# A change to a kernel

A Trainium2 kernel in Tile. Each change is traced through the code before it is run; then its result is given, and at the end why.

## The inputs

From the reference program:

~~~python
D_MODEL = 1024
BATCH = 1
SEQ = 256
DEPTH = 2
N_HEADS = 16
HEAD_DIM = D_MODEL // N_HEADS
D_FF = 4 * D_MODEL
N_A_LAYERS = DEPTH // 2
N_B_LAYERS = DEPTH - N_A_LAYERS
MOBA_BLOCK = 256
MOBA_TOPK = 3
MOBA_Q_CHUNK = 16
FOX_Q_BLOCK = 128
RMS_EPS = 1e-6
NEG_INF = -1e30
DEPTH_2 = 1
EXPAND = 2
D_MIX = EXPAND * D_MODEL
D_SSD = D_MIX // 2
D_MLA = D_MIX - D_SSD
SSD_HEAD_DIM = 64
SSD_HEADS = D_SSD // SSD_HEAD_DIM
SSD_GROUPS = 2
SSD_HPG = SSD_HEADS // SSD_GROUPS
SSD_STATE = 128
CONV_WIDTH = 4
CHUNK = 128
MLA_HEADS = 8
QK_NOPE = 64
QK_ROPE = 32
QK_DIM = QK_NOPE + QK_ROPE
V_HEAD = D_MLA // MLA_HEADS
Q_LORA = 384
KV_LORA = 256
ROPE_THETA = 10000.0
Q_BLOCK = 128
D_FF_2 = 2816
N_MOD = 9
EPS = 1e-6
D_CONV = D_SSD + 2 * SSD_GROUPS * SSD_STATE
IN_WIDTHS = (D_SSD, D_SSD, SSD_GROUPS * SSD_STATE, SSD_GROUPS * SSD_STATE,
             SSD_HEADS, Q_LORA, KV_LORA, QK_ROPE)
D_IN_PROJ = sum(IN_WIDTHS)
IN_SPLITS = tuple(int(v) for v in np.cumsum(IN_WIDTHS)[:-1])
def setup_inputs(seed=0):
    out = dict(first_inputs(seed))
    for name, value in second_inputs(seed + 1).items():
        if name != "x":
            out[name + "_2"] = value
    return out
def setup_inputs(seed=0):
    import zlib
    import numpy as np
    out = dict(_drawn_inputs(seed))
    spreads = {}
    factors = {'attn_norm': 8.0,
     'kv_norm': 8.0,
     'mlp_norm': 3.275,
     'final_norm': 2.708,
     'conv_b_2': 7.442,
     'd_skip_2': 7.442,
     'ssd_norm_w_2': 3.302,
     'q_norm_w_2': 8.0,
     'kv_norm_w_2': 3.142,
     'mla_norm_w_2': 3.257,
     'norm_ffn2_2': 3.438}
    for name, (base, spread) in spreads.items():
        noise = np.random.default_rng([zlib.crc32(name.encode()), seed]).standard_normal(out[name].shape)
        drawn = base * np.exp(spread * noise) if base else spread * noise
        out[name] = __import__('jax').numpy.asarray(drawn.astype(out[name].dtype))
    for name, factor in factors.items():
        out[name] = (out[name] * factor).astype(out[name].dtype)
    return out
~~~

## The kernel

This version passes the check below. Parts that the changes do not touch are left out, as marked.

~~~python
import math
from contextlib import ExitStack
import concourse.bass as bass
import concourse.tile as tile
from concourse import mybir
from concourse._compat import with_exitstack
from concourse.bass_isa import ReduceOp
F32 = mybir.dt.float32
F32R = mybir.dt.float32r
I32 = mybir.dt.int32
AF = mybir.ActivationFunctionType
OP = mybir.AluOpType
AX = mybir.AxisListType
S = 256
D = 1024
H = 16
NEG = -1e30
EPS = 1e-6
TP = 128
F2 = 2816
D_CONV = 1536
INV_FREQ = [10000.0 ** (-i / 16.0) for i in range(16)]
@with_exitstack
def kernel_body(ctx: ExitStack, tc: tile.TileContext, a: dict, out: bass.AP):
    nc = tc.nc
    PE, ACT, DVE, POOL = nc.tensor, nc.scalar, nc.vector, nc.gpsimd
    def pool(name, bufs, **kw):
        return ctx.enter_context(tc.tile_pool(name=name, bufs=bufs, **kw))
    WB, RB = 5, 5
    const = pool("const", 1)
    rawp = pool("rawp", RB)
    whp = pool("whp", WB)
    res = pool("res", 1)
    b4 = pool("b4", 6)
    s2 = pool("s2", 3)
    adap = pool("adap", 2)
    tiny = pool("tiny", 24)
    trp = pool("trp", 4)
    cbp = pool("cbp", 3)
    dram = pool("dram", 1, space=bass.MemoryType.DRAM)
    psa = pool("psa", 4, space=bass.MemoryType.PSUM)
    psm = pool("psm", 4, space=bass.MemoryType.PSUM)
    ctx.enter_context(tc.manual_schedule())
    def acc_ps(shape=(TP, 512)):
        return psa.tile(list(shape), F32, tag="acc", name="acc")
    def mm_ps(shape=(TP, 512)):
        return psm.tile(list(shape), F32, tag="mm", name="mm")
    BUFS = {"x": 4, "q": 12, "m": 10, "ra": 3, "rb": 6, "pr": 3, "pT": 4, "gm": 3, "rr": 1}
    def sb(tag, shape=(TP, 512), dt=F32, name=None):
        return s2.tile(list(shape), dt, tag=tag, name=name or tag, bufs=BUFS[tag])
    def big(shape=(TP, D), name="b"):
        return b4.tile(list(shape), F32, tag="b", name=name)
    def tt(shape, name="t", dt=F32):
        return tiny.tile(list(shape), dt, tag="t", name=name)
    def f(ap):
        return ap.bitcast(F32)
    def tok(t):
        return slice(t * TP, (t + 1) * TP)
    def cols(s):
        return slice(s * 512, (s + 1) * 512)
    sides = []
    def start(gen):
        s = [gen, 1]
        sides.append(s)
        return s
    def advance(s):
        try:
            s[1] = next(s[0]) or 1
        except StopIteration:
            sides.remove(s)
    def tick():
        for s in list(sides):
            s[1] -= 1
            if s[1] <= 0:
                advance(s)
    def finish(*some):
        while any(s in sides for s in some):
            for s in some:
                if s in sides:
                    advance(s)
    plan = []
    ready = {}
    at = {"dma": 0, "prep": 0, "live": 0}
    ada_order = [(None, j, half, kk) for j in range(9) for half in range(2) for kk in range(4)]
    mixed = {"rate": 0.0, "due": 0.0}
    def slab(w, r0, nk, c0, n, gain=None, m=None):
        m = m or max(1, 1024 // n)
        got = []
        for k in range(0, nk, m):
            j = min(m, nk - k)
            plan.append((w, r0 + k * TP, j, c0, n, None if gain is None else gain[k:k + j]))
            got.append(len(plan) - 1)
            mixed["due"] += mixed["rate"]
            if mixed["due"] >= 1 and ada_order:
                mixed["due"] -= 1
                plan.append(ada_order.pop(0))
        return got
    def load_ahead():
        while at["dma"] < min(len(plan), at["prep"] + RB):
            e = plan[at["dma"]]
            if e[0] is None:
                j, half, kk = e[1:]
                raw = rawp.tile([TP, 2, 512], F32, tag="raw", name="raw")
                src = a["w_ada_2"][0, kk * 256:(kk + 1) * 256, j * D + half * 512:j * D + half * 512 + 512]
            else:
                w, r, m, c0, n, _ = e
                raw = rawp.tile([TP, m, n], F32, tag="raw", name="raw")
                src = w[r:r + m * TP, c0:c0 + n]
            nc.sync.dma_start(raw, src.rearrange("(k p) f -> p k f", p=TP))
            ready[at["dma"]] = raw
            at["dma"] += 1
    def prepare():
        i = at["prep"]
        raw, e = ready.pop(i), plan[i]
        at["prep"] += 1
        if e[0] is None:
            ada_step(raw, *e[1:])
            return
        m, n, gain = e[2], e[4], e[5]
        hi = whp.tile([TP, m, n], F32R, tag="wh", name="wh")
        lo = whp.tile([TP, m, n], F32R, tag="wl", name="wl")
        if gain is None:
            ACT.copy(hi, raw)
            DVE.tensor_tensor(lo, raw, f(hi), op=OP.subtract)
        else:
            for k in range(m):
# ... lines 127 to 129 left out
        ready[i] = [(hi[:, k], lo[:, k]) for k in range(m)]
        at["live"] += 1
    def feed():
        load_ahead()
        while at["prep"] < len(plan) and at["live"] < WB:
            prepare()
            load_ahead()
    def take(i):
        feed()
        return ready[i]
    def done(i):
        ready.pop(i)
        at["live"] -= 1
    def by_t(xT, t):
        return [(x[0][:, j, tok(t)], x[1][:, j, tok(t)]) for x in xT for j in range(4)]
    def part(p, xs, ws, first, last):
        for n, ((xh, xl), (wh, wl)) in enumerate(zip(xs, ws)):
            PE.matmul(p, lhsT=xh, rhs=wh, start=first and n == 0, stop=False)
            PE.matmul(p, lhsT=xh, rhs=wl, start=False, stop=False)
            PE.matmul(p, lhsT=xl, rhs=wh, start=False, stop=last and n == len(ws) - 1)
    def by_token(idx, xs, ps, first=True, last=True, token_first=False, after=None, before=None):
        at_k = [sum(plan[i][2] for i in idx[:n]) for n in range(len(idx))]
        order = [(n, t) for t in range(2) for n in range(len(idx))] if token_first else \
            [(n, t) for n in range(len(idx)) for t in range(2)]
        for n, t in order:
            if before is not None:
                before(t, at_k[n])
            ws = take(idx[n])
            part(ps[t], xs(t)[at_k[n]:at_k[n] + len(ws)], ws, first and n == 0, last and n == len(idx) - 1)
            if t == 1:
                done(idx[n])
            if after is not None and n == len(idx) - 1:
                after(t)
            tick()
    def by_feature(idx, xT, ps, before=None):
        k = 0
        for i in idx:
            if before is not None:
                before(k)
            for wh, wl in take(i):
                xh, xl = (z[:, k % 4, :] for z in xT[k // 4])
                for n in range(2 * len(ps)):
                    c = slice(n * TP, (n + 1) * TP)
                    o = ps[n // 2][:, n % 2, :]
                    PE.matmul(o, lhsT=wh[:, c], rhs=xh, start=k == 0 and n % 2 == 0, stop=False)
                    PE.matmul(o, lhsT=wh[:, c], rhs=xl, start=False, stop=False)
                    PE.matmul(o, lhsT=wl[:, c], rhs=xh, start=False, stop=k == 7 and n % 2 == 1)
                k += 1
                if k % 2:
# ... lines 179 to 181 left out
    def pair(tag, shape=(TP, 512)):
        return sb(tag, shape, F32R, tag + "h"), sb(tag, shape, F32R, tag + "l")
    def split(hi, lo, src):
        ACT.copy(hi, src)
        DVE.tensor_tensor(lo, src, f(hi), op=OP.subtract)
    def transposed_into(hi, lo, blocks):
        p = mm_ps((TP, len(blocks), TP))
        for j, b in enumerate(blocks):
            PE.transpose(p[:, j, :], b, ident)
        split(hi, lo, p)
    def blocks(x, n=4):
        return [x[:, k * TP:(k + 1) * TP] for k in range(n)]
    def transposed(bl, tag):
        hi, lo = pair(tag, (TP, len(bl), TP))
        transposed_into(hi, lo, bl)
        return [(hi[:, j, :], lo[:, j, :]) for j in range(len(bl))]
    def new_xT():
        return [pair("x", (TP, 4, S)) for _ in range(2)]
    def into_xT(xT, t, s, bl):
        if not xT:
            xT += new_xT()
        hi, lo = xT[s]
        transposed_into(hi[:, :, tok(t)], lo[:, :, tok(t)], bl)
    def hidden_part(q):
        hi, lo = pair("m", (TP, 2, S))
        split(hi, lo, q)
        return [(hi[:, j, :], lo[:, j, :]) for j in range(2)]
    def by_block(hT):
        return lambda t: [(x[:, tok(t)], y[:, tok(t)]) for x, y in hT]
    def square_sum(ss, i, x, n):
        junk = sb("ra", name="junk")
        ACT.activation(out=junk[:, 0:x.shape[1]], in_=x, func=AF.Square, scale=n ** -0.5, accum_out=ss[:, i:i + 1])
    def mean_square(parts, n, eps=EPS):
        ss = tt((TP, 2), "ss")
        for i, x in enumerate(parts):
            square_sum(ss, i, x, n)
        return total(ss, len(parts), eps)
    def total(ss, n, eps):
        v = tt((TP, 1), "v")
        if n == 2:
            DVE.tensor_scalar(v, ss[:, 0:1], ss[:, 1:2], eps, op0=OP.add, op1=OP.add)
        else:
            DVE.tensor_scalar(v, ss[:, 0:1], eps, None, op0=OP.add)
        return v
    def rsqrt(v):
        y = tt((TP, 1), "y")
        POOL.tensor_tensor(y, v, minus_half, op=OP.pow)
        return y
    def halves(x):
        return [x[:, 0:512], x[:, 512:1024]]
    def row_bc(src, n, dst, queue=None):
        (queue or nc.gpsimd).dma_start(dst, src.unsqueeze(0).to_broadcast([TP, n]))
        return dst
    def log1p_of(e, shape):
# ... lines 236 to 244 left out
            DVE.scalar_tensor_tensor(out=r, in0=r, scalar=1.0 / c, in1=q, op0=OP.add, op1=OP.mult)
        DVE.scalar_tensor_tensor(out=r, in0=r, scalar=1.0, in1=z, op0=OP.add, op1=OP.mult)
        DVE.tensor_scalar(r, r, 2.0, None, op0=OP.mult)
        return r
    ident = const.tile([TP, TP], F32)
    POOL.memset(ident, 0.0)
    POOL.affine_select(out=ident, in_=ident, pattern=[[-1, TP]], compare_op=OP.not_equal,
                       fill=1.0, base=0, channel_multiplier=1)
    minus_half = const.tile([TP, 1], F32)
    POOL.memset(minus_half, -0.5)
    h = [res.tile([TP, D], F32, name=f"h{t}") for t in range(2)]
    def columns(n, parts, queue):
        rows = sb("ra", (TP, TP), name="rows")
        r = 0
        for src in parts:
            m = src.shape[0]
            queue.dma_start(rows[r:r + m, :], src)
            r += m
        c = const.tile([TP, n], F32, name=f"cols{n}")
        p = mm_ps((TP, n))
        PE.transpose(p, rows[0:n, :], ident[0:n, 0:n])
        DVE.tensor_copy(c, p)
        return c
    def col_list(c, i, n):
        return [c[:, i + k:i + k + 1] for k in range(n)]
    cols0 = columns(16, [a["attn_norm"].rearrange("l (k p) -> (l k) p", p=TP)], nc.scalar)
    for t in range(2):
        nc.sync.dma_start(h[t], a["x"][0, tok(t), :])
    g_attn = [col_list(cols0, 0, 8), col_list(cols0, 8, 8)]
    cols1 = const.tile([TP, 24], F32)
    cols2 = const.tile([TP, 89], F32)
    g_mlp = [col_list(cols1, 0, 8), col_list(cols1, 8, 8)]
    g_kv = col_list(cols1, 16, 8)
    def plan_attention(qkv, w_o):
        ids = {}
        for g in range(2):
            for n in ((2, 0, 1) if g == 0 else (0, 1, 2)):
                w, c0, gain = qkv[n]
                ids["qkv"[n], g] = slab(w, 0, 8, c0 + g * 512, 512, gain)
        for g in range(2):
            for s in range(2):
                ids["o", g, s] = slab(w_o, g * 512, 4, s * 512, 512)
        return ids
    def plan_hidden(ups, w_down, cuts, rate):
        up, down = [], []
        for j in range(len(cuts) + 1):
            mixed["rate"] = rate if 0 < j < len(cuts) - 1 else 0.0
            if j < len(cuts):
                c0, n = cuts[j]
                up.append([slab(w, 0, 8, c0, n, g, m=2 if n == 512 else 4) for w, g in ups])
            if j > 0:
                c0, n = cuts[j - 1]
                down.append([slab(w_down, c0, n // TP, s * 512, 512) for s in range(2)])
        mixed.update(rate=0.0, due=0.0)
        return up, down
    MLP_CUTS = [(j * 512, 512) for j in range(8)]
    FFN_CUTS = [(0, 512), (2560, 256)] + [(j * 512, 512) for j in range(1, 5)]
    wq = a["moba_w_qkv"][0]
    w_in, w_out = a["w_in_2"][0], a["w_out_2"][0]
    A0 = plan_attention([(wq, n * D, g_attn[0]) for n in range(3)], a["w_o"][0])
    M0 = plan_hidden([(a["w_up"][0], g_mlp[0])], a["w_down"][0], MLP_CUTS, 0.5)
    A1 = plan_attention([(a["fox_w_q"][0], 0, g_attn[1]), (a["w_kv"], 0, g_kv), (a["w_kv"], D, g_kv)], a["w_o"][1])
    M1 = plan_hidden([(a["w_up"][1], g_mlp[1])], a["w_down"][1], MLP_CUTS, 0.5)
    F1 = plan_hidden([(a["ffn1_w_gate_2"][0], None), (a["ffn1_w_up_2"][0], None)], a["ffn1_w_down_2"][0], FFN_CUTS,
                     0.75)
    X = {"dt": slab(w_in, 0, 8, 2560, 400), "ckv": slab(w_in, 0, 8, 2960, 288, m=2),
         "bc": slab(w_in, 0, 8, D + 1024, 512)}
    for hf in range(2):
        X["uq", hf] = slab(a["w_uq_2"][0], 0, 3, hf * 384, 384, col_list(cols2, 60, 3))
        for q in range(2):
            X["ukv", hf, q] = slab(a["w_ukv_2"][0], 0, 2, hf * 768 + q * 384, 384, col_list(cols2, 63, 2))
    for g in range(2):
        X["xs", g] = slab(w_in, 0, 8, D + g * 512, 512)
    for g in range(2):
        X["z", g] = slab(w_in, 0, 8, g * 512, 512)
    for n, (r0, c) in enumerate(((D, 73), (D + 512, 77), (0, 65), (512, 69))):
        for s in range(2):
            X["out", n, s] = slab(w_out, r0, 4, s * 512, 512, col_list(cols2, c, 4))
    F2 = plan_hidden([(a["ffn2_w_gate_2"][0], None), (a["ffn2_w_up_2"][0], None)], a["ffn2_w_down_2"][0], FFN_CUTS,
                     0.0)
    load_ahead()
    ones = const.tile([TP, TP], F32)
    POOL.memset(ones, 1.0)
    upper = const.tile([TP, TP], F32)
    POOL.affine_select(out=upper, in_=ones, pattern=[[1, TP]], compare_op=OP.is_ge,
                       fill=0.0, base=0, channel_multiplier=-1)
    after = const.tile([TP, TP], F32)
    POOL.affine_select(out=after, in_=ones, pattern=[[-1, TP]], compare_op=OP.is_gt,
                       fill=0.0, base=0, channel_multiplier=1)
    dist = const.tile([TP, S], F32)
    POOL.iota(dist, pattern=[[-1, S]], base=TP, channel_multiplier=1, allow_small_or_imprecise_dtypes=True)
    POOL.affine_select(out=dist, in_=dist, pattern=[[-1, S]], compare_op=OP.is_ge, fill=1e32,
                       base=TP, channel_multiplier=1)
    mask = const.tile([TP, S], F32)
    POOL.memset(mask, 0.0)
    POOL.affine_select(out=mask, in_=mask, pattern=[[-1, S]], compare_op=OP.is_ge, fill=NEG,
                       base=TP, channel_multiplier=1)
    ada = {}
    def ada_step(raw, j, half, kk):
        if kk == 0:
            if half == 0:
                ada[j] = dram.tile([1, D], F32, name=f"mod{j}")
            acc = adap.tile([TP, 512], F32, tag="ada", name="ada")
            POOL.memset(acc, 0.0)
            nc.gpsimd.dma_start(acc[0:1, :], a["b_ada_2"][:, j * D + half * 512:j * D + half * 512 + 512])
            ada["acc"] = acc
        acc = ada["acc"]
        for i in range(2):
            k = 2 * kk + i
            DVE.scalar_tensor_tensor(out=acc, in0=raw[:, i, :], scalar=c_act[:, k:k + 1], in1=acc,
                                     op0=OP.mult, op1=OP.add)
        if kk == 3:
            POOL.partition_all_reduce(acc, acc, TP, ReduceOp.add)
            row = acc[0:1, :]
            if j in (2, 8):
                POOL.tensor_scalar(row, row, 0.5, None, op0=OP.mult)
            nc.gpsimd.dma_start(ada[j][:, cols(half)], row)
    norm2 = [a["norm_ffn1_2"][0], a["norm_mix_2"][0], a["norm_ffn2_2"][0]]
    def modulation(j):
        m = big(name="mod")
        nc.gpsimd.dma_start(m, ada[j].to_broadcast([TP, D]))
        if j % 3 == 1:
            g = row_bc(norm2[j // 3], D, big(name="gn"))
            POOL.tensor_scalar(m, m, 1.0, None, op0=OP.add)
            POOL.tensor_tensor(m, m, g, op=OP.mult)
        return m
    def attention(halves_, scores, biased, values, put, ready_v=lambda: True, spacing=2):
        sc, ex, pT = {}, {}, {}
        waiting = []
        n = len(halves_)
        for s in range(n + 1):
            if waiting and ready_v():
                give(waiting.pop(0), halves_, pT, values, put)
            if s >= 1:
                t, nh = halves_[s - 1][:2]
                pr, sm = ex.pop(s - 1)
                p = mm_ps((TP, nh * (t + 1), TP))
                for i in range(nh):
                    for kb in range(t + 1):
                        PE.transpose(p[:, i * (t + 1) + kb, :], pr[:, i, kb * TP:(kb + 1) * TP], ident)
                o = sb("pT", (TP, nh * (t + 1), TP))
                ACT.copy(o, p)
# ... lines 387 to 390 left out
            if s < n:
# ... lines 392 to 394 left out
                pr = sb("pr", (TP, nh, (t + 1) * TP))
                scale = biased(s, pr, sc.pop(s))
                m = tt((TP, nh), "m")
                DVE.tensor_reduce(out=m, in_=pr, axis=AX.X, op=OP.max, negate=True)
# ... lines 399 to 405 left out
            yield spacing
        while waiting:
            if ready_v():
                give(waiting.pop(0), halves_, pT, values, put)
            yield 1
    def give(i, halves_, pT, values, put):
        t, nh = halves_[i][:2]
        o_T, rs = pT.pop(i)
        vs = values(i)
        n = vs[0][0].shape[1]
        o = mm_ps((TP, nh, n))
        for j in range(nh):
            for kb in range(t + 1):
                PE.matmul(o[:, j, :], lhsT=o_T[:, j * (t + 1) + kb, :], rhs=vs[j][kb], start=kb == 0, stop=kb == t)
        put(i, o, rs)
    HALVES = [(0, 4, 0, 0), (0, 4, 0, 1), (1, 2, 0, 0), (1, 2, 0, 1), (1, 2, 4, 0), (1, 2, 4, 1)]
    def heads_attention(g, q, k, v, bias, mixT):
        mix = [None, None]
        def head(i, j):
            return HALVES[i][2] + HALVES[i][3] + 2 * j
        def scores(i):
            t, nh, h0, half = HALVES[i]
            got = [mm_ps((TP, nh, (t + 1) * TP)) for _ in range(2)]
            for j in range(nh):
                blk, b = divmod(h0 // 2 + j, 2)
                for e in range(2):
                    r = slice(64 * e, 64 * e + 64)
                    PE.matmul(got[e][:, j, :], lhsT=q[blk][r, b, tok(t)], rhs=k[blk][r, b, 0:(t + 1) * TP],
                              start=True, stop=True)
            return {i: got[0], i + 1: got[1]}
# ... lines 436 to 448 left out
        def values(i):
            t, nh = HALVES[i][:2]
            return [[v[kb][:, head(i, j) * 64:(head(i, j) + 1) * 64] for kb in range(t + 1)] for j in range(nh)]
        def put(i, o, rs):
            t, nh, h0, e = HALVES[i]
            if mix[t] is None:
                mix[t] = sb("rb", (TP, 8, 64), name="mix")
            DVE.tensor_tensor(mix[t][:, h0 + e:h0 + 2 * nh:2, :], o, rs.unsqueeze(2).to_broadcast([TP, nh, 64]),
                              op=OP.mult)
        def run():
            yield from attention(HALVES, scores, biased, values, put, lambda: len(v) == 2, 3 if g == 0 else 2)
            for t in range(2):
                mixT[t] += transposed(blocks(mix[t].rearrange("p a b -> p (a b)")), "m")
                yield 1
        return run()
    def attention_layer(layer, ids, xT, vs, chains, next_chain):
        rstd, rrow = [], []
        def before(t, k):
            finish(chains[t][k // 4])
        def roots():
# ... lines 469 to 478 left out
            for t in range(2):
                PE.transpose(p[:, tok(t)], ys[t], ident)
            r = sb("rr", (TP, S), name="rrow")
            ACT.copy(r, p)
            rrow.append(r)
        def values(g, v):
            ps = [acc_ps() for _ in range(2)]
            rt = []
            def before0(t, k):
                if g == 0:
                    before(t, k)
                    if t == 1 and k == 4:
                        rt.append(start(roots()))
            def evacuate(t):
                if g == 0 and t == 0:
                    return
                for u in (range(2) if g == 0 else (t,)):
                    if g == 0 and u == 0:
                        finish(*rt)
                    o = sb("q", name="vtok")
                    ACT.mul(o, ps[u], rstd[u])
                    v.append(o)
            by_token(ids["v", g], lambda t: by_t(xT, t), ps, before=before0, after=evacuate)
        def queries(n, g):
            ps = [acc_ps((TP, 2, S)) for _ in range(2)]
            by_feature(ids[n, g], xT, ps)
            got = []
            for p in ps:
                o = sb("q", (TP, 2, S), name=n + "T")
                DVE.tensor_tensor(o, p, rrow[0].unsqueeze(1).to_broadcast([TP, 2, S]), op=OP.mult)
                got.append(o)
            return got
# ... lines 511 to 526 left out
        finish(chain0)
        acc = [[acc_ps() for _ in range(2)] for _ in range(2)]
        for s in range(2):
            by_token(ids["o", 0, s], lambda t: mixT[0][t], [acc[t][s] for t in range(2)], last=False)
        finish(chain1)
        def update(t, s):
            DVE.tensor_tensor(h[t][:, cols(s)], acc[t][s], h[t][:, cols(s)], op=OP.add)
            next_chain(t, s)
        token_first([ids["o", 1, s] for s in range(2)], lambda t: mixT[1][t], acc, False, update, True)
    def token_first(ids, xs, acc, first, update, by_half=False):
        for t, s in ((0, 0), (1, 0), (0, 1), (1, 1)) if by_half else ((0, 0), (0, 1), (1, 0), (1, 1)):
            n = 0
            for i in ids[s]:
                ws = take(i)
                part(acc[t][s], xs(t)[n:n + len(ws)], ws, first and n == 0, i == ids[s][-1])
                n += len(ws)
                if t == 1:
                    done(i)
                if i == ids[s][-1]:
                    update(t, s)
                tick()
    def raw_chain(xT, ss, vs):
        chains = [[None, None], [None, None]]
        def chain(t, s):
            if s == 0:
                ss[t] = tt((TP, 2), "ss")
            square_sum(ss[t], s, h[t][:, cols(s)], D)
            yield 1
            into_xT(xT, t, s, blocks(h[t][:, cols(s)]))
            if s == 1:
                vs[t].append(total(ss[t], 2, EPS))
        def go(t, s):
            chains[t][s] = start(chain(t, s))
        return chains, go
    def residual_chain():
        xT, vs = [], [[], []]
        chains, go = raw_chain(xT, [None, None], vs)
        return xT, vs, chains, go
    def hidden(plans, cuts, up, update, by_half=False):
        acc = [[None, None], [None, None]]
        made = None
        ups, downs = plans
        for j in range(len(cuts) + 1):
            new = up(j, ups[j]) if j < len(cuts) else None
            if j == 1:
                acc = [[acc_ps() for _ in range(2)] for _ in range(2)]
            if 0 < j < len(cuts):
                for s in range(2):
                    by_token(downs[j - 1][s], by_block(made), [acc[t][s] for t in range(2)], first=j == 1, last=False)
            elif j == len(cuts):
                token_first(downs[j - 1], by_block(made), acc, False, lambda t, s: update(t, s, acc[t][s]),
                            by_half)
            made = new
    def mlp(layer, plans, xT, vs, chains, next_chain, between=lambda j: None, by_half=True):
        r2 = [None, None]
# ... lines 582 to 584 left out
            def before(k):
                if j == 0:
                    finish(chains[0][k // 4], chains[1][k // 4])
# ... lines 588 to 600 left out
        def update(t, s, p):
            DVE.scalar_tensor_tensor(out=h[t][:, cols(s)], in0=p, scalar=r2[t], in1=h[t][:, cols(s)],
                                     op0=OP.mult, op1=OP.add)
            next_chain(t, s)
        hidden(plans, MLP_CUTS, up, update, by_half)
    def forget_bias(xT, rstd, bias):
# ... lines 607 to 617 left out
        for t in range(2):
            PE.transpose(p[:, t, :], fT[:, tok(t)], ident[0:H, 0:H])
        for t in range(2):
            DVE.scalar_tensor_tensor(out=y[:, t, :], in0=p[:, t, :], scalar=rstd[t], in1=bf_bc,
                                     op0=OP.mult, op1=OP.add)
        e = tt((TP, 2, H), "fe")
        DVE.scalar_tensor_tensor(out=e, in0=y, scalar=-1.0, in1=y, op0=OP.mult, op1=OP.min)
        ACT.activation(out=e, in_=e, func=AF.Exp)
        yield 1
        l1 = log1p_of(e, (TP, 2, H))
        lf = tt((TP, 2, H), "lf")
        DVE.scalar_tensor_tensor(out=lf, in0=y, scalar=0.0, in1=l1, op0=OP.min, op1=OP.subtract)
        yield 2
        p = mm_ps((TP, 2, H))
# ... lines 632 to 635 left out
        c = const.tile([TP, 2, H], F32, name="c")
# ... lines 637 to 639 left out
        for t in range(2):
            PE.transpose(p[:, tok(t)], c[:, t, :], ident)
        cT = sb("ra", (H, S), name="cT")
        ACT.mul(cT, p, -1.0)
        cd = dram.tile([H, S], F32, name="cd")
        nc.gpsimd.dma_start(cd, cT)
        x1s = []
        for r in range(0, H, 4):
            x1 = big((TP, 4, S), "fb1")
            nc.gpsimd.dma_start(x1, cd[r:r + 4, :].unsqueeze(0).to_broadcast([TP, 4, S]))
            x1s.append(x1)
        yield 4
        def build(g):
            x0 = big((TP, 8, TP), "fb0")
            bias[0].append(x0)
            bias[1].extend(x1s[2 * g:2 * g + 2])
            for q in range(2):
                x1 = x1s[2 * g + q]
                r = 8 * g + 4 * q
                for i in range(4):
                    DVE.scalar_tensor_tensor(out=x0[:, 4 * q + i, :], in0=x1[:, i, 0:TP],
                                             scalar=c[:, 0, r + i:r + i + 1], in1=mask[:, TP:S],
                                             op0=OP.add, op1=OP.add)
                    DVE.scalar_tensor_tensor(out=x1[:, i, :], in0=x1[:, i, :], scalar=c[:, 1, r + i:r + i + 1],
                                             in1=mask, op0=OP.add, op1=OP.add)
                    if i % 2:
                        yield 1
        yield from build(0)
        bias.append(start(build(1)))
    const_tiles = {n: const.tile([TP, H], F32, name=n) for n in ("bf_bc", "dtb_bc", "a_bc", "ds_bc")}
    bf_bc, dtb_bc, a_bc, ds_bc = const_tiles.values()
    c_act = const.tile([TP, 8], F32)
    sin = const.tile([TP, 2, 16], F32)
    cos = const.tile([TP, 2, 16], F32)
    wf = [const.tile([TP, 8, H], F32R, name=n) for n in ("wfh", "wfl")]
    def fill_columns(c, parts):
        rows = sb("rb", (TP, TP), name="rows")
        r = 0
        for src in parts:
            m = src.shape[0]
            nc.gpsimd.dma_start(rows[r:r + m, :], src)
            r += m
        yield 4
        p = mm_ps((TP, r))
        PE.transpose(p, rows[0:r, :], ident[0:r, 0:r])
        DVE.tensor_copy(c, p)
    def setup():
        by_row = [a["conv_w_2"][0].rearrange("w (k p) -> (w k) p", p=TP)] + \
            [a[n][0].rearrange("(k p) -> k p", p=TP)
             for n in ("conv_b_2", "q_norm_w_2", "kv_norm_w_2", "ssd_norm_w_2", "mla_norm_w_2", "c_2")]
        yield from fill_columns(cols1, [a["mlp_norm"].rearrange("l (k p) -> (l k) p", p=TP),
                                        a["kv_norm"].rearrange("(k p) -> k p", p=TP)])
        raw = sb("rb", (TP, 8, H), name="wf")
        nc.gpsimd.dma_start(raw, a["w_f"].rearrange("(k p) f -> p k f", p=TP))
        for n, t in (("b_f", bf_bc), ("dt_bias_2", dtb_bc), ("a_log_2", a_bc), ("d_skip_2", ds_bc)):
            row_bc(a[n] if n == "b_f" else a[n][0], H, t)
        pos_i = tt((TP, 2), "pos_i", I32)
        nc.gpsimd.dma_start(pos_i, a["positions_2"].rearrange("o (t p) -> p (o t)", p=TP))
        POOL.tensor_tensor(raw, raw, cols1[:, 16:24].unsqueeze(2).to_broadcast([TP, 8, H]), op=OP.mult)
        POOL.tensor_copy(wf[0], raw)
        POOL.tensor_tensor(wf[1], raw, f(wf[0]), op=OP.subtract)
        yield from fill_columns(cols2, by_row)
        POOL.tensor_scalar(cols2[:, 0:60], cols2[:, 0:60], 0.5, None, op0=OP.mult)
        pos = tt((TP, 2), "pos")
        POOL.tensor_copy(pos, pos_i)
        freq = tt((TP, 16), "freq")
        for i in range(16):
            POOL.memset(freq[:, i:i + 1], INV_FREQ[i])
        ang = tt((TP, 2, 16), "ang")
        turns = tt((TP, 2, 16), "turns")
        DVE.tensor_tensor(ang, pos.unsqueeze(2).to_broadcast([TP, 2, 16]),
                          freq.unsqueeze(1).to_broadcast([TP, 2, 16]), op=OP.mult)
        DVE.tensor_scalar(turns, ang, 1.0 / (2 * math.pi), 12582912.0, op0=OP.mult, op1=OP.add)
        DVE.tensor_scalar(turns, turns, 12582912.0, None, op0=OP.subtract)
        p1, p2 = 6.28125, 2029.0 / 2 ** 20
        for c in (p1, p2, 2 * math.pi - p1 - p2):
            DVE.scalar_tensor_tensor(out=ang, in0=turns, scalar=-c, in1=ang, op0=OP.mult, op1=OP.add)
        DVE.tensor_scalar(ang, ang, 3.1415925, -3.1415925, op0=OP.min, op1=OP.max)
        yield 1
        ACT.activation(out=c_act, in_=cols2[:, 81:89], func=AF.Silu)
        ACT.activation(out=sin, in_=ang, func=AF.Sin)
        DVE.scalar_tensor_tensor(out=ang, in0=ang, scalar=-1.0, in1=ang, op0=OP.mult, op1=OP.max)
        DVE.tensor_scalar(ang, ang, -1.0, math.pi / 2, op0=OP.mult, op1=OP.add)
        ACT.activation(out=cos, in_=ang, func=AF.Sin)
        ACT.activation(out=a_bc, in_=a_bc, func=AF.Exp)
    def modulated(xT, t, src, r, shift, gain):
        ys = []
        for s in range(2):
            y = sb("rb", name="hn")
            DVE.scalar_tensor_tensor(out=y, in0=src[s], scalar=r, in1=gain[:, cols(s)], op0=OP.mult, op1=OP.mult)
            ys.append(y)
        for s in range(2):
            DVE.tensor_tensor(ys[s], ys[s], shift[:, cols(s)], op=OP.add)
        yield 1
        for s in range(2):
            into_xT(xT, t, s, blocks(ys[s]))
    def add_gated(acc, t, s, gate):
        y = sb("ra", name="gated")
        DVE.tensor_tensor(y, acc, gate[:, cols(s)], op=OP.mult)
        DVE.tensor_tensor(h[t][:, cols(s)], h[t][:, cols(s)], y, op=OP.add)
    def norm_chain(shift, gain):
        xT, ss, chains = [], [None, None], [None, None]
        def rest(t):
            yield 1
            r = rsqrt(total(ss[t], 2, EPS))
            yield 1
            yield from modulated(xT, t, halves(h[t]), r, shift, gain)
        def go(t, s):
            if s == 0:
                ss[t] = tt((TP, 2), "ss")
            square_sum(ss[t], s, h[t][:, cols(s)], D)
            if s == 1:
                chains[t] = start(rest(t))
        return xT, chains, go
    def two_norms_chain(fin, shift, gain):
        xT, ss, su, u, chains = [], [None, None], [None, None], [[], []], [None, None]
        def rest(t):
            yield 1
            v, w = total(ss[t], 2, EPS), total(su[t], 2, 0.0)
            DVE.scalar_tensor_tensor(out=w, in0=v, scalar=EPS, in1=w, op0=OP.mult, op1=OP.add)
            rr, r = rsqrt(w), rsqrt(v)
            yield 1
            yield from modulated(xT, t, u[t], rr, shift, gain)
            for s in range(2):
                DVE.tensor_scalar(h[t][:, cols(s)], u[t][s], r, None, op0=OP.mult)
        def go(t, s):
            if s == 0:
                ss[t], su[t] = tt((TP, 2), "ss"), tt((TP, 2), "su")
            y = sb("rb", name="u")
            DVE.tensor_tensor(y, h[t][:, cols(s)], fin[:, cols(s)], op=OP.mult)
            square_sum(ss[t], s, h[t][:, cols(s)], D)
            square_sum(su[t], s, y, D)
            u[t].append(y)
            if s == 1:
                chains[t] = start(rest(t))
        return xT, chains, go
    def ffn(plans, xT, chains, gate, next_chain, between):
        pending = []
        def first_up(ids):
            parts = [pair("m", (TP, 2, S)) for _ in range(2)]
            sg = []
            def gates(t):
                x = sb("ra", name="sg")
                ACT.activation(out=x, in_=ps[t], func=AF.Silu)
                sg.append(x)
            def chain(t, q):
                yield 1
                for i, (hi, lo) in enumerate(parts):
                    transposed_into(hi[:, :, tok(t)], lo[:, :, tok(t)], blocks(q)[2 * i:2 * i + 2])
            def products(t):
                q = sb("rb", name="gu")
                DVE.tensor_tensor(q, sg[t], ps[t], op=OP.mult)
                pending.append(start(chain(t, q)))
# ... lines 793 to 819 left out
        def update(t, s, p):
            add_gated(p, t, s, gate() if callable(gate) else gate)
            next_chain(t, s)
        hidden(plans, FFN_CUTS, up, update)
    def rope(dst, src, t, n):
        c, s = (x[:, t, :].unsqueeze(1).to_broadcast([TP, n, 16]) for x in (cos, sin))
        u1, u2 = src[:, :, 0:16], src[:, :, 16:32]
        m = [trp.tile([TP, n, 16], F32, tag="tr", name="tr") for _ in range(4)]
        for o, u, w in ((m[0], u1, c), (m[1], u2, s), (m[2], u2, c), (m[3], u1, s)):
            DVE.tensor_tensor(o, u, w, op=OP.mult)
        DVE.tensor_tensor(dst[:, :, 0:16], m[0], m[1], op=OP.subtract)
        DVE.tensor_tensor(dst[:, :, 16:32], m[2], m[3], op=OP.add)
    def head_T(x, name):
        p = mm_ps((TP, 4, TP))
        for i in range(4):
            PE.transpose(p[0:96, i, :], x[:, i, :], ident)
        o = sb("q", (TP, 4, TP), name=name)
        ACT.copy(o[0:96], p[0:96])
        return o
    def mixer(xT, chains, gate, next_chain, between):
        kern = [col_list(cols2, w * 12, 12) for w in range(4)]
        kbias = col_list(cols2, 48, 12)
        dtr = keep.tile([TP, 2, H], F32, name="dtr")
        dt = keep.tile([TP, 2, H], F32, name="dt")
        dA = keep.tile([TP, 2, H], F32, name="dA")
        decay = keep.tile([TP, H], F32, name="decay")
        ea = keep.tile([TP, H], F32, name="ea")
        kr = [keep.tile([TP, 32], F32, name=f"kr{t}") for t in range(2)]
        cqT, ckT, rq, rk = [[], []], [[], []], [None, None], [None, None]
        latent = []
        def steps():
            e = tt((TP, 2, H), "dte")
            DVE.scalar_tensor_tensor(out=e, in0=dtr, scalar=-1.0, in1=dtr, op0=OP.mult, op1=OP.min)
            ACT.activation(out=e, in_=e, func=AF.Exp)
            yield 2
# ... lines 855 to 864 left out
        def latent_chain(x, n, dst, r, t, eps_n):
            ss = tt((TP, 2), "ss")
            square_sum(ss, 0, x[:, 0:eps_n], eps_n)
            yield 1
            r[t] = rsqrt(total(ss, 1, EPS))
            dst[t] += transposed(blocks(x, n), "m")
        def queries(t):
            DVE.tensor_tensor(dtr[:, t, :], ps1[t][:, 0:H], dtb_bc, op=OP.add)
            x = sb("rb", (TP, 384), name="cq")
            ACT.copy(x, ps1[t][:, H:400])
            latent.append(start(latent_chain(x, 3, cqT, rq, t, 384)))
            if t == 1:
                latent.append(start(steps()))
        def keys(t):
            x = sb("rb", (TP, 288), name="ckv")
            ACT.copy(x, ps2[t])
            latent.append(start(latent_chain(x, 2, ckT, rk, t, 256)))
            rope(kr[t].unsqueeze(1), x[:, 256:288].unsqueeze(1), t, 1)
# ... lines 883 to 905 left out
        def by_head(x):
            return x.rearrange("p (h d) -> p h d", d=64)
        def inputs(g, ps):
# ... lines 909 to 911 left out
            for t in range(2):
                p = mm_ps((TP, 4, TP))
                for c in range(4):
                    PE.transpose(p[:, c, :], xf[c // 2][:, c % 2, tok(t)], ident)
                x, y = sb("m", name="xs"), sb("m", name="xdt")
                ACT.copy(x, p.rearrange("p a b -> p (a b)"))
                for o, w in ((y, dt[:, t, 8 * g:8 * g + 8]), (x, ds_bc[:, 8 * g:8 * g + 8])):
                    POOL.tensor_tensor(by_head(o), by_head(x), w.unsqueeze(2).to_broadcast([TP, 8, 64]), op=OP.mult)
                xs_tok[t][g], xdt[t][g] = x, y
                yield 1
# ... lines 922 to 927 left out
        def query_heads(x, t):
            rope(x[:, :, 64:96], x[:, :, 64:96], t, 4)
            yield 1
            qT[t].append(head_T(x, "qT"))
        def key_heads(x, t):
            POOL.tensor_copy(x[:, :, 64:96], kr[t].unsqueeze(1).to_broadcast([TP, 4, 32]))
            yield 1
            kT[t].append(head_T(x, "kT"))
        for hf in range(2):
            ps = [mm_ps((TP, 4, 96)) for _ in range(2)]
            def q_out(t):
                x = sb("rb", (TP, 4, 96), name="qtok")
                ACT.mul(x, ps[t], rq[t])
                heads.append(start(query_heads(x, t)))
# ... lines 942 to 946 left out
                def kv_out(t):
                    ACT.mul(ktok[t][:, 2 * q:2 * q + 2, 0:64], ps[t][:, :, 0:64], rk[t])
                    ACT.mul(vt[t][:, 2 * q:2 * q + 2, :], ps[t][:, :, 64:192], rk[t])
                    if q == 1:
                        heads.append(start(key_heads(ktok[t], t)))
                        v[t].append(vt[t])
# ... lines 953 to 957 left out
        def scores(i):
            t, nh, g = halves_[i]
            p = mm_ps((TP, nh, (t + 1) * TP))
            for j in range(nh):
                hf, hd = divmod(g + j, 4)
                for kb in range(t + 1):
                    PE.matmul(p[:, j, tok(kb)], lhsT=qT[t][hf][0:96, hd, :], rhs=kT[kb][hf][0:96, hd, :],
                              start=True, stop=True)
            return {i: p}
        def biased(i, pr, sc):
            t, nh, g = halves_[i]
            mk = (mask[:, TP:S] if t == 0 else mask).unsqueeze(1).to_broadcast([TP, nh, (t + 1) * TP])
            DVE.tensor_tensor(pr, sc, mk, op=OP.add)
            return 1.0 / math.sqrt(96.0)
        def values(i):
            t, nh, g = halves_[i]
            return [[v[kb][(g + j) // 4][:, (g + j) % 4, :] for kb in range(t + 1)] for j in range(nh)]
        def put(i, o, rs):
            t, nh, g = halves_[i]
            DVE.tensor_tensor(ym[t][:, g * TP:(g + nh) * TP].rearrange("p (h d) -> p h d", d=TP), o,
                              rs.unsqueeze(2).to_broadcast([TP, nh, TP]), op=OP.mult)
        def latent_attention():
            yield from attention(halves_, scores, biased, values, put)
            ss = [tt((TP, 2), "ss") for _ in range(2)]
            for t in range(2):
                for s in range(2):
                    square_sum(ss[t], s, ym[t][:, cols(s)], D)
            yield 1
            r = [rsqrt(total(ss[t], 2, EPS)) for t in range(2)]
            yield 1
            for t in range(2):
                for s in range(2):
                    ACT.mul(ym[t][:, cols(s)], ym[t][:, cols(s)], r[t])
            yield 1
            for s in range(2):
                for t in range(2):
                    ymT[t] += transposed(blocks(ym[t][:, cols(s)]), "q")
                    yield 1
        ps = [acc_ps((TP, 2, S)) for _ in range(2)]
# ... lines 997 to 1003 left out
        def ssd(g):
            hs = slice(8 * g, 8 * g + 8)
            p = mm_ps((TP, TP))
            PE.transpose(p, bT[:, g, 0:TP], ident)
            bt = cbp.tile([TP, TP], F32, tag="cb", name="bt")
            ACT.copy(bt, p)
            xd = sb("rb", name="xdd")
            POOL.tensor_tensor(by_head(xd), by_head(xdt[0][g]), decay[:, hs].unsqueeze(2).to_broadcast([TP, 8, 64]),
                               op=OP.mult)
            cb = []
            for t in range(2):
                p = mm_ps((TP, TP))
                PE.matmul(p, lhsT=bT[:, g, tok(t)], rhs=cT[:, g, tok(t)], start=True, stop=True)
                x = cbp.tile([TP, TP], F32, tag="cb", name="cb")
                DVE.tensor_tensor(x, p, upper, op=OP.mult)
# ... lines 1019 to 1021 left out
            prev = None
            for s in range(len(units) + 2):
                if s < len(units):
                    t, b = units[s]
                    h0 = 8 * g + 4 * b
                    m = sb("gm", (TP, 4, TP))
                    POOL.tensor_tensor(m, after.unsqueeze(1).to_broadcast([TP, 4, TP]),
                                       dA[:, t, h0:h0 + 4].unsqueeze(2).to_broadcast([TP, 4, TP]), op=OP.mult)
                    ms[s] = m
                if s >= 2:
                    t, b = units[s - 2]
                    m, y = ms.pop(s - 2), xs_tok[t][g]
                    p = mm_ps((TP, 256))
                    for i in range(4):
# ... lines 1036 to 1038 left out
                    DVE.tensor_tensor(y[:, b * 256:(b + 1) * 256], y[:, b * 256:(b + 1) * 256], p, op=OP.add)
                if 1 <= s <= len(units):
                    t, b = units[s - 1]
                    m = ms[s - 1]
# ... lines 1043 to 1052 left out
                if s == 3:
                    p = mm_ps()
                    PE.matmul(p, lhsT=cT[:, g, tok(1)], rhs=prev, start=True, stop=True)
                    yo = sb("ra", (TP, 8, 64), name="yo")
                    DVE.tensor_tensor(yo, by_head(p), ea[:, hs].unsqueeze(2).to_broadcast([TP, 8, 64]), op=OP.mult)
# ... lines 1058 to 1077 left out
        def state_space(g, sz):
            yield from ssd(g)
            while len(sz) < 2:
                yield 1
            yield from gated(g, sz)
# ... lines 1083 to 1087 left out
        for g in range(2):
            psz = [acc_ps() for _ in range(2)]
            def z_out(t):
                th = sb("ra", name="th")
                ACT.activation(out=th, in_=psz[t], func=AF.Tanh, scale=0.5)
                y = sb("pT", name="sz")
                DVE.scalar_tensor_tensor(out=y, in0=th, scalar=1.0, in1=psz[t], op0=OP.add, op1=OP.mult)
                sz[g].append(y)
            by_token(X["z", g], xs, psz, after=z_out)
            if g == 0:
                finish(in1)
                between()
                ssd1 = start(state_space(1, sz[1]))
        acc = [[acc_ps() for _ in range(2)] for _ in range(2)]
        for n in range(3):
            if n == 2:
                finish(ssd0)
            src = ymT if n < 2 else yT
            for s in range(2):
                by_token(X["out", n, s], lambda t: src[t][4 * (n % 2):4 * (n % 2) + 4], [acc[t][s] for t in range(2)],
                         first=n == 0, last=False)
        finish(ssd1)
        def update(t, s):
            add_gated(acc[t][s], t, s, gate)
            next_chain(t, s)
        token_first([X["out", 3, s] for s in range(2)], lambda t: yT[t][4:8], acc, False, update)
    keep = const
    xT, vs, chains, go = residual_chain()
    for t in range(2):
# ... lines 1117 to 1127 left out
    def ahead1(j):
        if j == 3:
            mods.update((i, modulation(i)) for i in range(3))
            fin = row_bc(a["final_norm"], D, big(name="fin"))
            late["ffn1"] = two_norms_chain(fin, mods[0], mods[1])
    mlp(1, M1, cur[0], cur[1], cur[2], lambda t, s: late["ffn1"][2](t, s), ahead1, False)
    def ahead2(j):
        if j == 3:
            mods.update((i, modulation(i)) for i in range(3, 6))
            late["mix"] = norm_chain(mods[3], mods[4])
    ffn(F1, late["ffn1"][0], late["ffn1"][1], mods[2], lambda t, s: late["mix"][2](t, s), ahead2)
    def ahead3():
        mods.update((i, modulation(i)) for i in range(6, 8))
        late["ffn2"] = norm_chain(mods[6], mods[7])
    mixer(late["mix"][0], late["mix"][1], mods[5], lambda t, s: late["ffn2"][2](t, s), ahead3)
    def ahead4(j):
        if j == 1:
            mods[8] = modulation(8)
            late["fin"] = row_bc(a["norm_final_2"], D, big(name="fin"))
    ss = [None, None]
    def last(t):
        yield 1
        r = rsqrt(total(ss[t], 2, EPS))
        for s in range(2):
            y = sb("rb", name="y")
            DVE.scalar_tensor_tensor(out=y, in0=h[t][:, cols(s)], scalar=r, in1=late["fin"][:, cols(s)],
                                     op0=OP.mult, op1=OP.mult)
            nc.sync.dma_start(out[0, tok(t), cols(s)], y)
    def go_last(t, s):
        if s == 0:
            ss[t] = tt((TP, 2), "ss")
        square_sum(ss[t], s, h[t][:, cols(s)], D)
        if s == 1:
            start(last(t))
    ffn(F2, late["ffn2"][0], late["ffn2"][1], lambda: mods[8], go_last, ahead4)
    finish(*sides)
_INS = ['x', 'attn_norm', 'moba_w_qkv', 'fox_w_q', 'w_o', 'kv_norm', 'w_kv', 'w_f', 'b_f', 'mlp_norm',
        'w_up', 'w_down', 'final_norm', 'c_2', 'positions_2', 'w_ada_2', 'b_ada_2', 'norm_ffn1_2',
        'ffn1_w_gate_2', 'ffn1_w_up_2', 'ffn1_w_down_2', 'norm_mix_2', 'w_in_2', 'conv_w_2', 'conv_b_2',
        'dt_bias_2', 'a_log_2', 'd_skip_2', 'ssd_norm_w_2', 'q_norm_w_2', 'w_uq_2', 'kv_norm_w_2',
        'w_ukv_2', 'mla_norm_w_2', 'w_out_2', 'norm_ffn2_2', 'ffn2_w_gate_2', 'ffn2_w_up_2',
        'ffn2_w_down_2', 'norm_final_2']
_OUTS = [((1, 256, 1024), 'float32')]
def kernel(**inputs):
# ... lines 1172 to 1178 left out
    for name in _INS:
        a = _np.ascontiguousarray(inputs[name])
        arrays[f"in_{name}_dram"] = a
        args[name] = nc.dram_tensor(f"in_{name}_dram", a.shape, _mybir.dt.from_np(a.dtype), kind="ExternalInput").ap()
    outs = []
    for i, (shape, dtype) in enumerate(_OUTS):
        dt = _mybir.dt.from_np(_np.dtype(dtype))
        outs.append(nc.dram_tensor(f"out_{i}_dram", shape, dt, kind="ExternalOutput").ap())
# ... lines 1187 to 1192 left out
~~~

## The check

Each version is built for the chip and then run in the instruction-level simulator with its race detector on. The run must end, and the outputs must be finite and agree with the reference within bounds. A version can fail by a data race, a semaphore race, a deadlock, NaN or inf, wrong values, a read of memory that it has not written, or a refusal by the build. The simulator fills memory that was never written with NaN and refuses most reads of bytes that still belong to an earlier tile. Tile gives a tile its slot at its first write; tiles of one tag take their slots in the order in which the code first writes them, while other ready work may be reordered; a deadlock over slots is found when the kernel is built.

## Change 1, to the kernel above

~~~diff
--- before.py
+++ after.py
@@ -34,7 +34,7 @@
     b4 = pool("b4", 6)
     s2 = pool("s2", 3)
     adap = pool("adap", 2)
-    tiny = pool("tiny", 24)
+    tiny = pool("tiny", 18)
     trp = pool("trp", 4)
     cbp = pool("cbp", 3)
     dram = pool("dram", 1, space=bass.MemoryType.DRAM)
@@ -95,8 +95,8 @@
                 mixed["due"] -= 1
                 plan.append(ada_order.pop(0))
         return got
-    def load_ahead():
-        while at["dma"] < min(len(plan), at["prep"] + RB):
+    def load_ahead(n=RB):
+        while at["dma"] < min(len(plan), at["prep"] + n):
             e = plan[at["dma"]]
             if e[0] is None:
                 j, half, kk = e[1:]
@@ -269,7 +269,7 @@
         return [c[:, i + k:i + k + 1] for k in range(n)]
     cols0 = columns(16, [a["attn_norm"].rearrange("l (k p) -> (l k) p", p=TP)], nc.scalar)
     for t in range(2):
-        nc.sync.dma_start(h[t], a["x"][0, tok(t), :])
+        nc.sync.dma_start(h[t][:, cols(0)], a["x"][0, tok(t), cols(0)])
     g_attn = [col_list(cols0, 0, 8), col_list(cols0, 8, 8)]
     cols1 = const.tile([TP, 24], F32)
     cols2 = const.tile([TP, 89], F32)
@@ -322,6 +322,9 @@
             X["out", n, s] = slab(w_out, r0, 4, s * 512, 512, col_list(cols2, c, 4))
     F2 = plan_hidden([(a["ffn2_w_gate_2"][0], None), (a["ffn2_w_up_2"][0], None)], a["ffn2_w_down_2"][0], FFN_CUTS,
                      0.0)
+    load_ahead(2)
+    for t in range(2):
+        nc.sync.dma_start(h[t][:, cols(1)], a["x"][0, tok(t), cols(1)])
     load_ahead()
     ones = const.tile([TP, TP], F32)
     POOL.memset(ones, 1.0)
@@ -340,19 +343,25 @@
     POOL.affine_select(out=mask, in_=mask, pattern=[[-1, S]], compare_op=OP.is_ge, fill=NEG,
                        base=TP, channel_multiplier=1)
     ada = {}
+    def ada_begin(n):
+        acc = adap.tile([TP, 512], F32, tag="ada", name="ada")
+        for q in range(2):
+            i = 2 * n + q
+            POOL.tensor_scalar(acc[:, q * 256:(q + 1) * 256], b_ada, ident[:, i:i + 1], None, op0=OP.mult)
+        return acc
     def ada_step(raw, j, half, kk):
+        n = 2 * j + half
         if kk == 0:
             if half == 0:
                 ada[j] = dram.tile([1, D], F32, name=f"mod{j}")
-            acc = adap.tile([TP, 512], F32, tag="ada", name="ada")
-            POOL.memset(acc, 0.0)
-            nc.gpsimd.dma_start(acc[0:1, :], a["b_ada_2"][:, j * D + half * 512:j * D + half * 512 + 512])
-            ada["acc"] = acc
+            ada["acc"] = ada.pop("next", None) or ada_begin(n)
         acc = ada["acc"]
         for i in range(2):
             k = 2 * kk + i
             DVE.scalar_tensor_tensor(out=acc, in0=raw[:, i, :], scalar=c_act[:, k:k + 1], in1=acc,
                                      op0=OP.mult, op1=OP.add)
+        if kk == 2 and n < 17:
+            ada["next"] = ada_begin(n + 1)
         if kk == 3:
             POOL.partition_all_reduce(acc, acc, TP, ReduceOp.add)
             row = acc[0:1, :]
@@ -551,7 +560,7 @@
             if s == 0:
                 ss[t] = tt((TP, 2), "ss")
             square_sum(ss[t], s, h[t][:, cols(s)], D)
-            yield 1
+            yield 2
             into_xT(xT, t, s, blocks(h[t][:, cols(s)]))
             if s == 1:
                 vs[t].append(total(ss[t], 2, EPS))
@@ -669,6 +678,7 @@
     const_tiles = {n: const.tile([TP, H], F32, name=n) for n in ("bf_bc", "dtb_bc", "a_bc", "ds_bc")}
     bf_bc, dtb_bc, a_bc, ds_bc = const_tiles.values()
     c_act = const.tile([TP, 8], F32)
+    b_ada = const.tile([TP, 256], F32)
     sin = const.tile([TP, 2, 16], F32)
     cos = const.tile([TP, 2, 16], F32)
     wf = [const.tile([TP, 8, H], F32R, name=n) for n in ("wfh", "wfl")]
@@ -684,6 +694,9 @@
         PE.transpose(p, rows[0:r, :], ident[0:r, 0:r])
         DVE.tensor_copy(c, p)
     def setup():
+        yield 16
+        POOL.memset(b_ada, 0.0)
+        nc.gpsimd.dma_start(b_ada[0:36, :], a["b_ada_2"].rearrange("o (k p) -> (o k) p", p=256))
         by_row = [a["conv_w_2"][0].rearrange("w (k p) -> (w k) p", p=TP)] + \
             [a[n][0].rearrange("(k p) -> k p", p=TP)
              for n in ("conv_b_2", "q_norm_w_2", "kv_norm_w_2", "ssd_norm_w_2", "mla_norm_w_2", "c_2")]
~~~

### Trace

1. The hunks, in order.
 - `tiny` goes from 24 to 18 slots under tag "t".
 - `load_ahead` takes a depth `n`, default RB = 5.
 - The load of `h[t]` is cut to `cols(0)`.
 - `load_ahead(2)`, the `cols(1)` loads and `load_ahead()` follow the planning code.
 - `ada_begin(n)` is new. It fills an "ada" tile from `b_ada` and two columns of `ident`. `ada_step` drops the memset and bias DMA, and begins the next tile at `kk == 2`.
 - `raw_chain` yields 2, formerly 1.
 - `b_ada`, [128, 256] F32 in `const`, is added.
 - `setup` opens with `yield 16`, then a memset of `b_ada` and a DMA into rows 0..35.

2. `load_ahead(2)`: at the call `at["dma"]` = 0 and `at["prep"]` = 0, so it loads entries 0 and 1. Then `load_ahead()` loads 2, 3 and 4. RB = 5 raw slots hold these, and no entry is loaded twice because `at["dma"]` advances.

3. Is any byte of `h` read before its load? The loads cover columns 0..511 and 512..1023 for t = 0, 1, all traced before `residual_chain()` at the bottom. The first readers are `square_sum(ss[t], s, h[t][:, cols(s)], D)` and the transposes, in chains started after that. Tile orders each read behind the DMA that wrote the range. All 1024 columns are covered.

4. `b_ada` arithmetic. The old bias slice began at j*1024 + half*512. With n = 2*j + half this is n*512.
 - The rearrange "o (k p) -> (o k) p" with p = 256 makes 9216/256 = 36 rows; row i holds elements 256i..256i+255.
 - `i = 2 * n + q` starts at 512n + 256q, placed in columns q*256 of `acc`.
 - First trip n = 0: rows 0, 1. Middle n = 9: rows 18, 19. Last n = 17: rows 34, 35.
 - `ident[:, i:i + 1]` is 1 on partition i and 0 elsewhere, so `acc` carries the bias once, on partition i.
 - `POOL.partition_all_reduce(acc, acc, TP, ReduceOp.add)` adds over partitions, so row 0 gets the bias plus the products, as before.
 - Rows 36..127 of `b_ada` are zero by the memset, so no NaN times zero arises. Both halves of `acc` are written.
 - All operands are F32 in SBUF, and the scalar is a [128, 1] operand starting at partition 0. GpSimd touches no PSUM here.

5. `ada` bookkeeping. The order from `ada_order` is (j, half, kk) with kk innermost, and plan order keeps it.
 - n = 0, kk = 0: no "next", so `ada_begin(0)`. At kk = 2, `ada["next"] = ada_begin(1)`. At kk = 3 the all-reduce acts on the local `acc`, still tile 0.
 - n = 1, kk = 0 pops tile 1. The `or` relies on a tile object being true; a 128-row object gives no printed reason to be false.
 - n = 17: the guard `n < 17` stops the prefetch.
 Can two slots block? Tile n+1 is first written while n is live, so it needs n-1 released. Tile n-1's last reader is `nc.gpsimd.dma_start(ada[j][:, cols(half)], row)`, traced at kk = 3 of n-1, which precedes kk = 2 of n. Its wait depends only on earlier work, so the GpSimd queue does not wait on itself.

6. Is `b_ada` written in trace order before the first `ada_begin(0)`? The memset and DMA precede, inside `setup`, the ACTIVATE that writes `c_act`, and every `ada_step` already needs `c_act`. The question is whether the 16-tick delay puts `setup` too late for `cols1`, `cols2` or `c_act`.

7. Tick count, on the footing that `setup` is started before layer 0 (its start is in the left-out lines before `ahead1`). `start` sets the counter to 1, so tick 1 reaches `yield 16` and tick 17 starts the body. `fill_columns(cols1)` yields 4, so `cols1` is written at tick 21. `cols2` follows at 25 and `c_act` at 26.
 - A0 has 24 qkv slabs (m = 2, four per 512 columns) and 8 output slabs, so plan entry 32 is the first needing `g_mlp` from `cols1`.
 - With WB = 5, entry 32 is prepared only after entry 27 is done.
 - Ticks by then from `by_token` alone: 8 for v of g = 0, 8 for v of g = 1, nearly 8 for output slabs 24..27. That is at least 23, past 21.
 - The body under `if k % 2` in `by_feature` is left out; any tick there only adds margin.
 The first ada entry is planned inside M0 at j = 1, after j = 0's up slabs. The remaining output slabs and `token_first` add 8 ticks before M0 computes, so `c_act` at 26 precedes it. `cols2` gains begin at X, and `wf` and `bf_bc` serve layer 1, far later.

8. Does the later `setup` crowd slots in A0? It now overlaps the head attention.
 - "rb" has 6: one `rows` or `wf` tile beside at most two `mix` tiles of g = 0, plus any in unseen lines. `rows` is read by its own transpose, and `raw` by GpSimd in the same stretch.
 - "mm" has 4: the filled `p` is copied out by the next traced line, and attention already needs such transient tiles beside pending scores.

9. `tiny` with 18 slots. Slots return to a free pool, so the count of live tiles matters.
 - A0 around tick 25: `rstd` 2; `pos_i`, `pos`, `freq`, `ang`, `turns` 5; attention row sums bounded by 4 "pT" tiles; about 4 transient `m` and sums. That is about 15.
 - `two_norms_chain`: r2 2, `rr` and `r` for t = 0, then `ss`, `su`, `v`, `w`, `rr`, `r` for t = 1, at most about 10.
 - The mixer: `rq`, `rk` 4, their `ss`/`v` transients, and `steps` with its log1p tiles, about 13.
 `log1p_of`, `forget_bias`, `steps` and `gated` are partly left out, so this is a printed-line estimate. It stays below 18.

10. SBUF total, per partition, before the change.
 - raw 20480, wh and wl 40960, h 8192, b 24576.
 - x 16384, q 24576, m 20480, ra 6144, rb 12288, pr 6144, pT 8192, gm 6144, rr 1024.
 - ada 4096, tiny 24*128 = 3072, tr 1024, cb 1536. Sum 205312.
 - Printed constants, padded to 32 bytes, about 7136, giving 212448.
 208 KiB is 212992. The change adds 1024 for `b_ada` and frees 6*128 = 768, so the total is about 212704, leaving at most about 288 bytes. Constants in left-out lines could use part of that; the printed lines do not overflow. The Trainium skill gives about 208 KiB as usable on its SBUF page, so the limit itself is approximate.

11. `yield 2` in `raw_chain`. Does a consumer see an unwritten `xT`? `before(t, k)` runs `finish(chains[t][k // 4])` ahead of each `part`, and the mlp's `before(k)` finishes both. `finish` advances regardless of the counter. `total` runs in chain (t, 1), whose forced finish comes after chain (t, 0)'s. `roots` starts at t = 1, k = 4, after both `vs` entries exist.

12. Weighing. No printed line yields a fault. The riskiest new access is the read of `b_ada` in `ada_begin(0)`, closed by the DMA into `b_ada[0:36, :]` standing ahead of `c_act` in `setup`. The remaining doubts are the thin SBUF margin, then the live count in `tiny`. The forecast is a pass.

Verdict before the run: it passes the check (chance of passing: 80 in 100).

### Result

The version deadlocked.

~~~text
DeadlockException: Deadlock detected!
Tile raw_134 (needed by I-135, InstDMACopy from kernel.py::109) is waiting for a slot of tag 'raw' (without tag= or offset=, a tile's tag is its name) of pool 'rawp' (bufs=5); all of that tag's slots are held by raw_124, raw_126, raw_128, raw_130, raw_132.
If the tiles on a line above must be live at the same time, raise bufs= for their tag or give some of them another tag.
  line 1200, in kernel: with _tile.TileContext(nc) as tc:
~~~

## Trying a fix

The message says that `raw_134`, needed by DMA `I-135`, finds all 5 "raw" slots held by `raw_124` to `raw_132`. The depth parameter `n` of `load_ahead` is overwritten by `w, r, m, c0, n, _ = e`, where `n` is the slab width. In `load_ahead(2)`, entry 0 sets it to 512, so the bound becomes min(len(plan), 0 + 512) and the loop runs past entry 1. The even steps of the six names fit one unbroken run. The sixth tile needs a slot whose readers are traced only in `prepare()`, after the loop, and under `tc.manual_schedule()` its waiting load holds up the `cols(1)` loads of `h[t]` written after it on the same engine. The parameter's name `n` set this off. A repair must keep the bound apart from the width; renaming the parameter cures both the `load_ahead(2)` and the default calls.

~~~diff
--- before.py
+++ after.py
@@ -96,6 +96,6 @@
                 plan.append(ada_order.pop(0))
         return got
-    def load_ahead(n=RB):
-        while at["dma"] < min(len(plan), at["prep"] + n):
+    def load_ahead(depth=RB):
+        while at["dma"] < min(len(plan), at["prep"] + depth):
             e = plan[at["dma"]]
             if e[0] is None:
~~~

With `depth` untouched by the unpacking, the first call loads entries 0 and 1 and the next one 2, 3 and 4, which fills five slots; a sixth load follows only a `prepare()`. The rename adds no tile or space. Faults hidden so far may show: 18 slots in `tiny`, an SBUF margin of at most about 288 bytes, or the delayed `setup`. The printed lines show none of these, so a pass is more likely than not. Chance of passing: 77 in 100.

The patched version passed the check.

The patched version builds and passes, so the rename cures the fault for the check, though it was not run on a chip. It adds no order and gives up no part of the change. The one edit serves each call of `load_ahead`, so no other place needs mending. The 18 slots of `tiny`, `b_ada` and the later `setup` passed together with it; no run tested any of them alone.

## Why change 1 failed

The deciding rule is that tiles of one tag are first written in code order, that each needs a free slot, and that under `tc.manual_schedule()` a load that waits for a slot holds up everything written after it on its engine, here the `cols(1)` loads of `h[t]`; the first two parts come from the check's own statement. That `n` is rebound inside the loop comes from the code. Before the change the same unpacking was harmless, because the bound used `RB`, a name that the loop never assigns.

On a chip. The build stops while the instructions are being ordered, so no program exists and nothing reaches a chip.

The trace in hindsight. Step 2 went wrong. It said that `load_ahead(2)` "loads entries 0 and 1" and that the next call loads 2, 3 and 4. It assumed that the argument's value survived the loop body, without running a second trip.

Writing down `n` after trip one gives 512, not 2. Trip two then tests 1 < min(len(plan), 512).

Step 1 noted the depth `n` but did not look for other uses of that name.

Step 12 repeated the error with "No printed line yields a fault" and put the remaining doubt on SBUF space and `tiny`. The patched version differs from the failing one by the rename alone, so neither of these stopped it.

To carry over. When a change adds a parameter to an existing function, look for every assignment to that name in the body, tuple unpacking included, and run a loop that tests it for a second trip with the rebound value.
